# A change to a kernel

A Trainium2 kernel in raw Bass. Each change is traced through the code before it is run; then its result is given, and at the end why.

## The inputs

From the reference program:

~~~python
D_MODEL = 2048
BATCH = 1
SEQ = 256
DEPTH = 2
HEAD_DIM = 128
EPS = 1e-6
DN_QK_HEADS = 8
DN_V_HEADS = 16
DN_DK = 128
DN_DV = 128
DN_CONV = 4
DN_CHUNK = 64
SW_HEADS = 8
SW_PATTERNS = ((128, 1), (512, 4), (2048, 16))
SW_GROUPS = 3
SW_BLOCK = 128
ROPE_THETA = 500000.0
ROPE_DIM = HEAD_DIM // 4
SC_WIDTH = 3072
SC_CONV = 3
A_Q = DN_QK_HEADS * DN_DK
A_K = DN_QK_HEADS * DN_DK
A_V = DN_V_HEADS * DN_DV
A_Z = A_V
B_Q = SW_GROUPS * SW_HEADS * HEAD_DIM
B_K = SW_HEADS * HEAD_DIM
B_V = SW_HEADS * HEAD_DIM
B_Z = B_V
HYB_IN = A_Q + A_K + A_V + A_Z + 2 * DN_V_HEADS + B_Q + B_K + B_V + B_Z
HYB_MIX = A_V + B_V
N_EVEN = (DEPTH + 1) // 2
N_ODD = DEPTH // 2
DEPTH_2 = 1
SSM_WIDTH = D_MODEL // 2
SSM_GROUP = 16
SSM_GROUPS = SSM_WIDTH // SSM_GROUP
SSM_STATE = 64
DT_MIN = 0.001
DT_MAX = 0.1
ATTN_HEADS = 8
ATTN_WIDTH = ATTN_HEADS * HEAD_DIM
MOBA_BLOCK = 256
MOBA_TOPK = 3
Q_BLOCK = 128
REL_BUCKETS = 32
REL_MAX_DIST = 128
D_FF = 4 * D_MODEL
N_MOD = 6
NEG_INF = -1e30
def setup_inputs(seed=0):
    out = dict(first_inputs(seed))
    for name, value in second_inputs(seed + 1).items():
        if name != "x":
            out[name + "_2"] = value
    return out
def setup_inputs(seed=0):
    import zlib
    import numpy as np
    out = dict(_drawn_inputs(seed))
    spreads = {}
    factors = {'rel_bias_2': 3.609,
     'norm_mix_g_2': 8.0,
     'ssm_a_re_2': 64.0,
     'ssm_a_im_2': 64.0,
     'ssm_log_dt_2': 64.0,
     'ssm_b_re_2': 64.0,
     'ssm_b_im_2': 64.0,
     'ssm_c_re_2': 64.0,
     'ssm_c_im_2': 64.0,
     'w_glu_2': 2.712,
     'b_glu_2': 61.92,
     'norm_mlp_g_2': 6.132,
     'norm_final_g_2': 7.811}
    for name, (base, spread) in spreads.items():
        noise = np.random.default_rng([zlib.crc32(name.encode()), seed]).standard_normal(out[name].shape)
        drawn = base * np.exp(spread * noise) if base else spread * noise
        out[name] = __import__('jax').numpy.asarray(drawn.astype(out[name].dtype))
    for name, factor in factors.items():
        out[name] = (out[name] * factor).astype(out[name].dtype)
    return out
~~~

## The kernel

This version passes the check below. Parts that the changes do not touch are left out, as marked.

~~~python
import math
import numpy as np
import concourse.bass as bass
from concourse import mybir
P = 128
T = 256
D = 2048
KC = D // P
EPS = 1e-6
NEG = -1e30
F32 = mybir.dt.float32
F32R = mybir.dt.float32r
# ... lines 13 to 18 left out
PATTERNS = 3
# ... lines 20 to 23 left out
FF_QUARTERS = 4
DK_SCALE = float(P) ** -0.5
SLAB_K = 2
SLAB_N = 4
# ... lines 28 to 35 stand in the diff
N_HYB = QK_HEADS * HYB_GROUPS_PER_HEAD
OUT_A_K, OUT_B_K = 16, 8
# ... lines 38 to 63 left out
HYC, HYC_N = offsets(HYB_CONST_WIDTHS)
LTC, LTC_N = offsets(LATE_CONST_WIDTHS)
def wait(eng, sem, value):
    if isinstance(value, int) and value <= 0:
        return
    eng.wait_ge(sem, value)
def program(nc, stack, ins, out_d):
    base0 = 16512
    top = [base0]
    named = [0]
    def place(name, shape, dt=F32):
        n = 4
        for s in shape[1:]:
            n *= s
        n = (n + 31) // 32 * 32
        t = nc.alloc_sbuf_tensor_at(name, list(shape), dt, offset=top[0])
        top[0] += n
        assert top[0] <= 229368, (name, top[0])
        return t
# ... lines 83 to 85 left out
    xs_at = top[0]
    xs = place("xs", [P, KC, 2 * T], F32R)
    tmp = place("tmp", [P, 4, T])
# ... lines 89 to 94 stand in the diff
    rn = place("rn", [P, 8])
    mhalf = place("mhalf", [P, 8])
    dnh = place("dnh", [P, 8])
    hid_at = top[0]
    hid = place("hid", [P, 24, 2 * T], F32R)
    arena = top[0]
# ... lines 101 to 115 left out
    ident, upper, ones = C("ident"), C("upper"), C("ones")
    top[0] = arena + 16384
    nsq0 = place("nsq0", [P, 4, T])
    nyb0 = place("nyb0", [P, 4, T])
    assert top[0] <= x_at
    top[0] = arena
    hyc = place("hyc", [P, HYC_N])
# ... lines 123 to 158 left out
    Sb = place("Sb", [P, PATTERNS, 384])
    Pb = place("Pb", [P, 384])
# ... lines 161 to 165 left out
    smx = place("smx", [P, 8])
    osb, sqo = AT, Dm
    yh = kb
    wab_at = nc.alloc_sbuf_tensor_at("wab", [P, KC, 32], F32, offset=wab_off)
# ... lines 170 to 177 stand in the diff
    pc = place("pc", [P, 4, 2 + T])
    yv = place("yv", [P, 4, T])
    sth = place("sth", [P, 4, T])
    sc_end = top[0]
    top[0] = x_at - 4 * (4 * SLAB + 512)
    ada_at = top[0]
# ... lines 184 to 191 stand in the diff
    def L(name):
# ... lines 193 to 204 stand in the diff
    sB = place("sB", [P, SSM_GROUPS, 16])
# ... lines 206 to 208 left out
    assert top[0] <= x_at, (top[0], x_at)
    top[0] = hid_at
# ... lines 211 to 217 left out
    top[0] = hid_at + 24 * 2 * T * 4
# ... lines 219 to 231 left out
    top[0] = second
    att = place("att", [P, 24, T])
    btab = place("btab", [P, 8, 256])
    assert top[0] <= x_at, (top[0], x_at)
    top[0] = hid_at + 24 * 2 * T * 4
# ... lines 237 to 243 left out
    toep = place("toep", [P, 8, 256])
    assert top[0] <= hid_at + 32 * 2 * T * 4
    top[0] = second
    sg = place("sg", [P, 4, T])
    mt = place("mt", [P, 4, T])
    macc = place("macc", [P, 4, T])
    assert top[0] <= ada_at
    fx = nc.alloc_sbuf_tensor_at("fx", [P, 4, T], F32, offset=second)
    def sem(name):
        return stack.enter_context(nc.semaphore(name))
    G = [stack.enter_context(nc.psum_tensor(f"gemm{n}", [P, 512], F32)) for n in range(4)]
    ps0, ps1, ps2, ps3 = [stack.enter_context(nc.psum_tensor(f"side{n}", [P, 512], F32)) for n in range(4)]
    stash = nc.dram_tensor("stash", (8, P, 4 * T), F32).ap()
    bias_dram = nc.dram_tensor("bias_scratch", (8, 512), F32).ap()
    raw_in = [sem(f"raw_in{n}") for n in range(RING)]
    ada_in = [sem(f"ada_in{n}") for n in range(ADA_RING)]
    hi_ready = sem("hi_ready")
    lo_ready = [sem(f"lo_ready{n}") for n in range(RING)]
# ... lines 262 to 268 stand in the diff
    dve_step, act_step, pool_step = sem("dve_step"), sem("act_step"), sem("pool_step")
    setup = sem("setup")
    Z = {}
    def S(name):
        if name not in Z:
            Z[name] = sem(name)
        return Z[name]
    def wait_lo(eng, q, slot):
        wait(eng, lo_ready[slot], q + 1)
    def walk(q0, nslabs, split, hook=None, slot0=0, pool=POOL_REST, after=None):
        for sl in range(nslabs):
            nxt = sl + AHEAD
            split(q0 + nxt // RING, nxt % RING, pool if after is None or nxt < nslabs else after)
            if hook is not None:
                hook(slot0 + 2 * sl)
                hook(slot0 + 2 * sl + 1)
    Q_OUTA = N_HYB * 2
    Q_OUTB = Q_OUTA + 4 * OUT_A_K // 8
    Q_SC = Q_OUTB + 4 * OUT_B_K // 8
    Q_SCOUT = Q_SC + 24 * 2
    Q_U = Q_SCOUT + 4 * 3
# ... lines 290 to 302 left out
    G_MRG = G_QKV + 2
    G_WO = G_MRG + 12
# ... lines 305 to 311 stand in the diff
    GATE_PE, GATE_ACT = {33: 0, 39: 1}, {18: 0, 35: 1, 37: 2, 41: 3}
# ... lines 313 to 319 left out
    A_SCOUT = 12
# ... lines 321 to 327 stand in the diff
        return ap.unsqueeze(1).to_broadcast([P, 4, ap.shape[1]])
# ... lines 329 to 345 stand in the diff
        def ada(g, m):
            if not (isinstance(g, int) and g == 0 and m < ADA_RING):
                sp.wait_ge(S("ada_used"), 8 * g + m - ADA_RING + 1)
            sp.dma_start(araw[:, m % ADA_RING, :], ins["ada"][8 * g + m]).then_inc(ada_in[m % ADA_RING], 16)
        def quads(q0, n, g, at, first=0):
            for sl in range(first, 4 * n):
# ... lines 352 to 354 left out
        sp.wait_ge(S("first_done"), 1)
# ... lines 356 to 363 left out
        sp.wait_ge(S("t_lo"), B_HEADS)
# ... lines 365 to 367 left out
        with sp.Fori(1, 4) as i:
            quads(Q_MRG + 4 * i, 4, A_MRG + i, ADA_2)
        with sp.Fori(0, 4) as i:
            quads(Q_WO + 2 * i, 2, A_WO + i, ADA_1)
        with sp.Fori(Q_FF, Q_END + 1) as q:
# ... lines 373 to 381 stand in the diff
        def group(g, q0, nslabs, rhs, ready, hook=None, slot0=0):
            for sl in range(nslabs):
                q, slot = q0 + sl // RING, sl % RING
                wait(pe, hi_ready, 4 * q + slot + 1)
                wait_lo(pe, q, slot)
                ready(sl)
                for n in range(SLAB_N):
                    if sl == 0:
                        wait(pe, bank_freed, 4 * g + n - 3)
                    for k in range(SLAB_K):
                        xk = rhs(sl * SLAB_K + k)
                        at = (k * SLAB_N + n) * P
                        first = sl == 0 and k == 0
                        last = sl == nslabs - 1 and k == SLAB_K - 1
                        mm(G[n][:, :], wh[:, slot, at:at + P], xk, start=first, stop=False,
                           skip_group_check=True)
                        op = mm(G[n][:, T:2 * T], wl[:, slot, at:at + P], xk[:, 0:T], start=False, stop=last,
                                skip_group_check=True)
# ... lines 400 to 403 left out
                    if hook is not None and n % 2 == 1:
                        hook(slot0 + 2 * sl + n // 2)
        def xs_of(k):
            return xs[:, k, :]
        def xs_wait(m):
            def ready(sl):
                if sl % 2 == 0:
# ... lines 411 to 425 stand in the diff
            op.then_inc(norm_bc, 1)
        def gates(step):
            if step == 0:
                pe.wait_ge(S("gate_dve"), 1)
                for c in range(2):
                    for k in range(KC):
# ... lines 432 to 542 left out
        def attn(k, it):
# ... lines 544 to 567 left out
            elif k == 6:
                pe.wait_ge(S("b_p"), it + 1)
# ... lines 570 to 572 left out
            elif k == 7:
                pe.wait_ge(S("b_pt"), it + 1)
                mm(ps3[:, 0:T], vnat[:, 0:P], PT[:, 0:T], start=True, stop=False, skip_group_check=True)
                mm(ps3[:, P:T], vnat[:, P:T], PT[:, T:T + P], start=False, stop=True,
                   skip_group_check=True).then_inc(S("bp_o"), 1)
        def heads(it):
            def hook(slot):
                if slot in DELTA_AT:
                    delta(DELTA_AT[slot], it)
# ... lines 582 to 592 stand in the diff
        def hid_of(chunks):
            return lambda k: hid[:, chunks[k], :]
        def outa_ready(sl):
            wait(pe, S("ya_lo"), 6)
            wait(pe, S("yb_lo"), 4)
        for gi in range(3):
            group(G_OUTA + gi, Q_OUTA + 2 * gi, 8, hid_of(outa_chunks), outa_ready, heads(7), 16 * gi)
        group(G_OUTA + 3, Q_OUTA + 6, 8, hid_of(outa_chunks), outa_ready)
        def outb_ready(sl):
            wait(pe, S("ya_lo"), 8)
            wait(pe, S("yb_lo"), 8)
# ... lines 604 to 616 left out
        def sc_ready(sl):
            if sl % 2 == 0:
                wait(pe, S("sc_lo"), sl // 2 + 1)
# ... lines 620 to 624 left out
        with pe.Fori(0, 2) as i:
            group(G_U + i, Q_U + 2 * i, 8, xs_of, xs_wait(2))
        def ssm(j):
            def hook(slot):
# ... lines 629 to 683 left out
        def att_in(sl):
            wait(pe, S("t_lo"), B_HEADS)
# ... lines 686 to 690 left out
        def mrg_ready(sl):
            if sl % 2 == 0:
                wait(pe, S("mrg_lo"), sl // 2 + 1)
# ... lines 694 to 697 left out
        with pe.Fori(0, FF_QUARTERS) as c:
            with pe.Fori(0, 4) as i:
                group(G_FF + 8 * c + i, Q_FF + 16 * c + 2 * i, 8, xs_of, xs_wait(3))
# ... lines 701 to 707 left out
    def _(act):
        A = nc.scalar.activation
        steps = [0]
        def link(op):
            steps[0] += 1
            op.then_inc(act_step, 1)
            act.wait_ge(act_step, steps[0])
        def restart():
            act.sem_clear(act_step)
            steps[0] = 0
        def split(q, slot, _):
            act.wait_ge(raw_in[slot], 16 * (q + 1))
            if not (isinstance(q, int) and q == 0):
                act.wait_ge(slab_used, 4 * q + slot - 3)
            A(wh[:, slot, :], raw[:, slot, :], ACT.Copy).then_inc(hi_ready, 1)
        def evac(g, q_end):
            for n in range(SLAB_N):
# ... lines 725 to 727 left out
                    act.wait_ge(slab_used, 4 * q_end)
# ... lines 729 to 741 stand in the diff
                if shift_of(n) is None:
                    A(o, y[:, :, :], ACT.Copy).then_inc(norm_hi, 1)
                else:
                    for j in range(4):
                        k = 4 * q + j
# ... lines 747 to 757 stand in the diff
                A(gt[:, 1, :], gt[:, 0, :], ACT.Exp, scale=-1.0).then_inc(S("gate_act"), 1)
# ... lines 759 to 767 left out
        def conv(slot, h):
# ... lines 769 to 771 left out
            elif slot == 30:
                act.wait_ge(S("d_silu"), h + 1)
                A(sqq[:, 0:2, :], qkv[:, 0:2, :], ACT.Square).then_inc(S("d_sq"), 1)
        def delta(s, it):
# ... lines 776 to 804 left out
            elif s == 26:
                act.wait_ge(S("p_o"), it + 1)
                A(osb[:, :, :], ps1[:, :], ACT.Copy)
                A(sqo[:, :, :], ps1[:, :], ACT.Square).then_inc(S("a_o"), 1)
# ... lines 809 to 812 left out
        def attn(k, it):
# ... lines 814 to 819 left out
            elif k == 5:
                act.wait_ge(S("b_mx"), it + 1)
                A(Sb[:, :, 0:P], Sb[:, :, 0:P], ACT.Exp, bias=smx[:, 0:1], accum_out=smx[:, 2:3])
                A(Sb[:, :, P:3 * P], Sb[:, :, P:3 * P], ACT.Exp, bias=smx[:, 1:2],
                  accum_out=smx[:, 3:4]).then_inc(S("ba_e"), 1)
# ... lines 825 to 830 left out
        def heads(it):
            def hook(slot):
                if slot in DELTA_AT:
                    delta(DELTA_AT[slot], it)
                if slot in ATTN_AT:
                    attn(ATTN_AT[slot], it)
# ... lines 837 to 843 stand in the diff
            conv(slot, 0)
        def both(h):
            before = heads(h - 1)
            def hook(slot):
                before(slot)
                conv(slot, h)
            return hook
        hyb(0, first_head)
# ... lines 852 to 858 stand in the diff
                act.dma_start(x[:], ins["x"]).then_inc(loads["xback"], 16)
            evac(G_OUTA + gi, Q_OUTA + 2 * gi + 2)
        with act.Fori(0, 4) as i:
            walk(Q_OUTB + i, 4, split)
# ... lines 863 to 865 left out
        with act.Fori(0, N_SC_ITER) as j:
# ... lines 867 to 870 left out
            A(sth[:, :, :], cc[:, :, :], ACT.Tanh, scale=0.5).then_inc(S("sca_t"), 1)
            act.wait_ge(S("sc_y"), j + 1)
            A(hid[:, bass.ds(4 * j, 4), 0:T], yv[:, :, :], ACT.Copy).then_inc(S("sc_hi"), 1)
# ... lines 874 to 877 left out
        A(trg[:, 4, :], trg[:, 4, :], ACT.Sin).then_inc(S("s_act"), 1)
# ... lines 879 to 885 stand in the diff
        act.dma_start(bb1[:], ins["b1"]).then_inc(loads["second"], 16)
        act.dma_start(bb2[:], ins["b2"]).then_inc(loads["second"], 16)
        act.dma_start(sC[:], ins["c12"]).then_inc(loads["second"], 16)
        act.dma_start(rel_sb[:], ins["rel"]).then_inc(loads["stash"], 16)
        with act.Fori(0, 2) as i:
            walk(Q_U + 2 * i, 8, split)
            evac(G_U + i, Q_U + 2 * i + 2)
        def ssm(j):
            def hook(slot):
                if slot == 0:
                    A(bs[:, 0, :], bb1[:, bass.ds(j * P, P)], ACT.Copy)
                    A(bs[:, 1, :], bb2[:, bass.ds(j * P, P)], ACT.Copy).then_inc(S("m_bs"), 1)
# ... lines 898 to 904 left out
        with act.Fori(0, SSM_CHUNKS) as j:
# ... lines 906 to 908 left out
            act.dma_start(stash[j], stage[:, :, :]).then_inc(loads["stash"], 16)
# ... lines 910 to 922 left out
        act.wait_ge(loads["stash"], 16 * 9)
        act.wait_ge(S("glu_lo"), 2)
        for n in range(4):
            act.dma_start(att[:, 4 * n:4 * n + 4, :], stash[n]).then_inc(loads["att"], 16)
# ... lines 927 to 931 left out
        act.wait_ge(loads["bias"], 16)
        for h in range(B_HEADS):
            act.dma_start(toep[:, h, :], bass.AP(tensor=bias_dram.tensor, offset=512 * h, ap=[[1, P], [1, 256]])
                          ).then_inc(loads["toep"], 16)
        with act.Fori(0, B_HEADS) as h:
            act.wait_ge(bank_freed, 4 * (G_QKV + 2))
            act.wait_ge(loads["att"], 64)
            A(qvs[:, 0, :], att[:, 3 * h, :], ACT.Copy, scale=DK_SCALE)
            A(qvs[:, 1, :], att[:, 3 * h + 2, :], ACT.Copy).then_inc(S("t_qv"), 1)
# ... lines 941 to 950 left out
        with act.Fori(0, 4) as i:
            for gi, n, q in ((0, 4, 0), (1, 8, 1), (2, 4, 3)):
                def first_gate(slot):
                    if gi == 1 and slot == 2:
                        act.dma_start(macc[:, :, :], stash[4 + i]).then_inc(loads["gate"], 16)
                walk(Q_MRG + 4 * i + q, n, split, first_gate)
                evac(G_MRG + 3 * i + gi, Q_MRG + 4 * i + q + n // 4)
                if gi == 1:
                    act.wait_ge(bank_freed, 4 * (G_MRG + 3 * i + gi) + 4)
                    A(sg[:, :, :], sg[:, :, :], ACT.Tanh, scale=0.5)
                    act.wait_ge(loads["gate"], 16 * i + 16)
                    A(macc[:, :, :], macc[:, :, :], ACT.Tanh, scale=0.5).then_inc(S("mg_t"), 1)
            act.wait_ge(S("mrg"), i + 1)
            A(hid2[:, bass.ds(16 + 4 * i, 4), 0:T], macc[:, :, :], ACT.Copy).then_inc(S("mrg_hi"), 1)
# ... lines 965 to 968 left out
        with act.Fori(0, FF_QUARTERS) as c:
            with act.Fori(0, 4) as i:
                walk(Q_FF + 16 * c + 2 * i, 8, split)
                evac(G_FF + 8 * c + i, Q_FF + 16 * c + 2 * i + 2)
                act.wait_ge(S("ff"), 4 * c + i + 1)
                A(hid2[:, bass.ds(4 * i, 4), 0:T], mt[:, :, :], ACT.Copy).then_inc(S("ff_hi"), 1)
# ... lines 975 to 981 stand in the diff
            if slot not in mine:
                return
            pool.wait_ge(hi_ready, 4 * q + slot + 1)
            if not (isinstance(q, int) and q == 0):
                pool.wait_ge(slab_used, 4 * q + slot - 3)
            nc.gpsimd.tensor_tensor(wl[:, slot, :], raw[:, slot, :], wh[:, slot, :].bitcast(F32),
                                    ALU.subtract).then_inc(lo_ready[slot], 1)
        def norm(n):
            pool.wait_ge(norm_var, n + 1)
            nc.gpsimd.tensor_tensor(rn[:, 0:2], nrm[:, 0:2], mhalf[:, 0:2], ALU.pow).then_inc(norm_rn, 1)
        def heads(it):
            def hook(slot):
                s = DELTA_AT.get(slot)
                if s == 0:
                    nc.gpsimd.tensor_copy(gsel[:, :], gcum_g(it))
                    pool.wait_ge(S("d_nrm"), it + 1)
                    nc.gpsimd.tensor_tensor(rn[:, 0:4], nrm[:, 0:4], mhalf[:, 0:4], ALU.pow
                                            ).then_inc(S("l_rn"), 1)
                elif s == 27:
                    pool.wait_ge(S("d_onrm"), it + 1)
                    nc.gpsimd.tensor_tensor(rn[:, 4:8], nrm[:, 4:8], mhalf[:, 4:8], ALU.pow
                                            ).then_inc(S("l_orn"), 1)
            return hook
        def gcum_g(it):
            return gnat[:, bass.ds(2 * it, 2), :]
# ... lines 1007 to 1022 stand in the diff
        norm(1)
        with pool.Fori(0, 48) as i:
            walk(Q_SC + i, 4, split)
        with pool.Fori(0, 12) as i:
# ... lines 1027 to 1034 stand in the diff
                    return
                g = TABLE_AT[slot]
                bc, bsn = (t[:, bass.ds(8 * j + g, 1), :].rearrange("p o a -> p (o a)").unsqueeze(2)
                           .to_broadcast([P, 16, 16]) for t in (cA, sA))
                sc_, ssn = (t[:, bass.ds(8 * j + g, 1), :].to_broadcast([P, 16, 16]) for t in (cB, sB))
# ... lines 1040 to 1063 left out
    def _(dve):
        tt, ts, stt = nc.vector.tensor_tensor, nc.vector.tensor_scalar, nc.vector.scalar_tensor_tensor
        steps = [0]
        def link(op):
            steps[0] += 1
            op.then_inc(dve_step, 1)
            dve.wait_ge(dve_step, steps[0])
        def restart():
            dve.sem_clear(dve_step)
            steps[0] = 0
        def split(q, slot, pools):
            if slot in pools:
                return
            dve.wait_ge(hi_ready, 4 * q + slot + 1)
            if not (isinstance(q, int) and q == 0):
                dve.wait_ge(slab_used, 4 * q + slot - 3)
            tt(wl[:, slot, :], raw[:, slot, :], wh[:, slot, :].bitcast(F32), ALU.subtract).then_inc(lo_ready[slot], 1)
        def add(g, n, out):
            dve.wait_ge(tmp_ready, 4 * g + n + 1)
            tt(out, G[n][:, 0:T], tmp[:, n, :], ALU.add).then_inc(bank_freed, 1)
        def added(g):
# ... lines 1085 to 1093 stand in the diff
                if m is None:
                    for j in range(4):
# ... lines 1096 to 1101 stand in the diff
                    k = 4 * q + j
                    op = stt(y[:, j, :], x[:, k, :], w[:, k:k + 1], ps1[:, 0:T], ALU.mult, ALU.mult)
                op.then_inc(norm_y, 1)
                dve.wait_ge(norm_y, 4 * m + q + 1)
                dve.wait_ge(norm_hi, 4 * m + q + 1)
                hi = xs[:, 4 * q:4 * q + 4, 0:T]
                lo = xs[:, 4 * q:4 * q + 4, T:2 * T]
                if shift_of(n) is None:
                    op = low(lo, y[:, :, :], hi)
                else:
                    for j in range(4):
                        k = 4 * q + j
                        op = stt(lo[:, j, :], y[:, j, :], shift_of(n)[:, k:k + 1], hi[:, j, :].bitcast(F32),
# ... lines 1115 to 1122 stand in the diff
        def ch(row):
# ... lines 1124 to 1126 left out
        def gates(step):
# ... lines 1128 to 1137 left out
            elif step == 2:
                dve.wait_ge(S("gate_act"), 4)
                ts(gt[:, 3, :], gt[:, 3, :], 1.0, None, ALU.add).then_inc(S("gate_dve"), 1)
# ... lines 1141 to 1176 left out
        def delta(s, it):
# ... lines 1178 to 1229 left out
            elif s == 27:
                dve.wait_ge(S("p_osum"), it + 1)
                ts(nrm[:, 4:8], ps2[:, 0:4], 1.0 / P, EPS, ALU.mult, ALU.add).then_inc(S("d_onrm"), 1)
# ... lines 1233 to 1241 left out
        def attn(k, it):
# ... lines 1243 to 1253 left out
            elif k in (3, 4, 5):
# ... lines 1255 to 1262 left out
                stt(Sb[:, sel[0], sel[1]], pv, DK_SCALE, m[:, sel[0], sel[1]], ALU.mult, ALU.add
                    ).then_inc(S("b_s"), 1)
                if k == 5:
                    dve.wait_ge(S("b_s"), 3 * it + 3)
# ... lines 1267 to 1280 stand in the diff
                dve.wait_ge(S("yb"), it + 1)
                dve.wait_ge(S("yb_hi"), it + 1)
                low(hid[:, 16 + it, T:2 * T], yb[:, :], hid[:, 16 + it, 0:T]).then_inc(S("yb_lo"), 1)
        def heads(it):
            def hook(slot):
                if slot in DELTA_AT:
                    delta(DELTA_AT[slot], it)
                if slot in ATTN_AT:
                    attn(ATTN_AT[slot], it)
# ... lines 1290 to 1296 stand in the diff
                           (zz[:, n, :] if n < 2 else bb[:, n - 2, :]) if gi == 1 else bb[:, n + 2, :])
# ... lines 1298 to 1301 left out
        def both(h):
            before = heads(h - 1)
            def hook(slot):
                before(slot)
# ... lines 1306 to 1323 stand in the diff
            for n in range(4):
                add(G_OUTB + i, n, uu[:, n, :])
            added(G_OUTB + i)
            dve.wait_ge(loads["xback"], 16)
            k4 = bass.ds(4 * i, 4)
# ... lines 1329 to 1334 stand in the diff
        link(ts(cact[:, :], cact[:, :], 0.5, None, ALU.mult))
        norm(1, 1, V("norm1"))
# ... lines 1337 to 1348 left out
        def beside(g, at, first=0):
            def hook(slot):
# ... lines 1351 to 1353 left out
        def ada_out(g):
            dve.wait_ge(S("ada_sum"), g + 1)
            tt(mod[:, bass.ds(4 * g, 4)], ps2[:, 0:4], V("b_ada", 4 * g, 4), ALU.add).then_inc(S("ada_mod"), 1)
        with dve.Fori(0, N_SC_ITER) as j:
            restart()
            for gi in range(4):
# ... lines 1360 to 1377 left out
                elif gi == 3:
                    dve.wait_ge(S("sca_t"), j + 1)
                    link(stt(cc[:, :, :], sth[:, :, :], 1.0, cc[:, :, :], ALU.add, ALU.mult))
                    stt(yv[:, :, :], yv[:, :, :], 0.5, cc[:, :, :], ALU.mult, ALU.mult).then_inc(S("sc_y"), 1)
# ... lines 1382 to 1402 left out
        ts(R[4], R[3], 0.5, None, ALU.mult).then_inc(S("s_dve"), 1)
# ... lines 1404 to 1419 left out
        link(tt(R[2], R[7], are, ALU.mult))
# ... lines 1421 to 1426 stand in the diff
            for n in range(4):
                add(G_SCOUT + i, n, uu[:, n, :])
# ... lines 1429 to 1434 stand in the diff
        norm(2, None, V("final1"), x_ready)
        dve.wait_ge(x_ready, 12)
        link(stt(norm_g[:, :], mod[:, 16:32], 1.0, V("mix"), ALU.add, ALU.mult))
        norm(3, 2, norm_g)
        link(ts(bgh[:, :], V("b_glu"), 0.5, None, ALU.mult))
        dve.wait_ge(xs_ready, 12)
        ts(mhalf[:, 0:1], mhalf[:, 0:1], 1.0, None, ALU.mult).then_inc(S("first_done"), 1)
# ... lines 1442 to 1464 left out
        def constants(step):
            if step == 0:
                for cP, sP in ((cB, sB), (cA, sA)):
                    nc.vector.memset(cP[:, :, 0:1], 1.0)
                    link(nc.vector.memset(sP[:, :, 0:1], 0.0))
                double(cB, sB, 1)
            elif step < 8:
                double(*((cB, sB) if step < 4 else (cA, sA)), 1 << step % 4)
            elif step == 8:
                dve.wait_ge(loads["second"], 64)
                link(ts(R[5], R[2], sgn, None, ALU.mult))
                link(ts(R[7], R[1], nsgn, None, ALU.mult))
                link(tt(T0, b1v, wide(R[1]), ALU.mult))
            elif step == 9:
                link(tt(T1, b2v, wide(R[5]), ALU.mult))
                link(tt(T0, T0, T1, ALU.add))
            elif step == 10:
                link(tt(T1, b2v, wide(R[7]), ALU.mult))
                link(tt(b2v, b1v, wide(R[2]), ALU.mult))
            elif step == 11:
                link(tt(b2v, b2v, T1, ALU.add))
                link(nc.vector.tensor_copy(b1v, T0))
            elif step == 12:
                link(ts(sC[:, 0, :, :], sC[:, 0, :, :], nsgn, None, ALU.mult))
                link(ts(sC[:, 1, :, :], sC[:, 1, :, :], -1.0, None, ALU.mult))
            elif step == 13:
                nc.vector.memset(cpad[:, :, :], 0.0).then_inc(S("s_dve"), 1)
                nc.vector.memset(rr[:, :], 0.0).then_inc(S("s_dve"), 1)
# ... lines 1493 to 1499 stand in the diff
            def hook(slot):
                if slot == 0:
                    dve.wait_ge(S("mp_bt"), j + 1)
                    for w in range(2):
                        op = tt(lb[:, w, :, :], ps0[:, w * P:(w + 1) * P].unsqueeze(1).to_broadcast([P, 8, P]),
# ... lines 1505 to 1522 left out
        with dve.Fori(0, SSM_CHUNKS) as j:
            restart()
            walk(Q_MIX + 2 * j, 8, split, ssm(j))
            dve.wait_ge(loads["stash"], 16 * j + 16)
# ... lines 1527 to 1536 left out
            ts(uT[:, j, :], yt[:, :], 0.5, None, ALU.mult).then_inc(S("m_yg"), 1)
# ... lines 1538 to 1557 left out
        tt(bvec[:, :], ps0[0:8, :], L("negrow")[0:8, :], ALU.add).then_inc(S("t_set"), 1)
# ... lines 1559 to 1562 left out
        with dve.Fori(0, B_HEADS) as h:
# ... lines 1564 to 1573 left out
            ts(mSb[:, P:3 * P], mSb[:, P:3 * P], msm[:, 5:6], None, ALU.mult).then_inc(S("t_p"), 1)
# ... lines 1575 to 1579 left out
        with dve.Fori(0, 4) as i:
            restart()
            for gi, n, q in ((0, 4, 0), (1, 8, 1), (2, 4, 3)):
# ... lines 1583 to 1592 left out
                elif gi == 2:
                    link(tt(mt[:, :, :], mt[:, :, :], sg[:, :, :], ALU.mult))
                    tt(macc[:, :, :], macc[:, :, :], mt[:, :, :], ALU.add).then_inc(S("mrg"), 1)
                    dve.wait_ge(S("mrg"), i + 1)
                    dve.wait_ge(S("mrg_hi"), i + 1)
# ... lines 1598 to 1604 stand in the diff
            for n in range(4):
                xk = x[:, 4 * i + n, :]
# ... lines 1607 to 1622 stand in the diff
                for n in range(4):
                    add(g, n, fx[:, n, :])
                added(g)
                stt(mt[:, :, :], fx[:, :, :], 0.0, fx[:, :, :], ALU.max, ALU.mult).then_inc(S("ff"), 1)
                dve.wait_ge(S("ff"), 4 * c + i + 1)
                dve.wait_ge(S("ff_hi"), 4 * c + i + 1)
# ... lines 1629 to 1636 stand in the diff
    out[:a.shape[0]] = a
    return out
def constant_tables():
# ... lines 1640 to 1665 left out
    hyc = {
# ... lines 1667 to 1678 left out
    top = (i < 64)
# ... lines 1680 to 1697 left out
def lay_out(i):
    f = {k: np.asarray(v) for k, v in i.items()}
    hyb = f["hyb_w_in"][0]
# ... lines 1701 to 1745 left out
    cst, hyc, ltc = constant_tables()
# ... lines 1747 to 1758 left out
def kernel(**inputs):
# ... lines 1760 to 1764 left out
    ins = {n: nc.dram_tensor(f"in_{n}", a.shape, F32, kind="ExternalInput").ap() for n, a in arrays.items()}
# ... lines 1766 to 1771 left out
~~~

## The check

Each version is built for the chip and then run in the instruction-level simulator with its race detector on. The run must end, and the outputs must be finite and agree with the reference within bounds. A version can fail by a data race, a semaphore race, a deadlock, NaN or inf, wrong values, a read of memory that it has not written, or a refusal by the build. The simulator fills memory that was never written with NaN and refuses most reads of bytes that still belong to an earlier tile. The race detector takes semaphore waits and drains, with what follows from them, as order. Queue order serves between TensorE's matmuls and transposes, except in the row-tile case below; on another engine it does not order a compute instruction's write after an earlier compute instruction's read, whatever the distance. It also counts as data races, when nothing orders them, two engines on one PSUM bank and 32-partition quadrant, reads included; two matmuls from different row tiles of one tiling mode into one bank and quadrant; and two Pool instructions in which different Q7 cores both read or both write the same 16 partitions, the cores being counted from each operand's start partition. A wait on an engine's compute instruction covers its earlier compute instructions. Most reads of SBUF or PSUM bytes last written under another tensor's name are refused, padding included.

## Change 1, to the kernel above

~~~diff
--- before.py
+++ after.py
@@ -28,8 +28,7 @@
 SLAB = SLAB_K * SLAB_N * P
 RING = 4
 AHEAD = 3
-POOL_HYB = (0, 1, 2, 3)
-POOL_SC = (1, 2, 3)
+POOL_ALL = (0, 1, 2, 3)
 POOL_REST = (1, 3)
 KSLABS = KC // SLAB_K
 HYB_GROUPS_PER_HEAD = 3
@@ -89,6 +88,7 @@
     vec = place("vec", [P, VEC_N])
     cst = place("cst", [P, CST_N])
     mod = place("mod", [P, 96])
+    norm_g = place("norm_g", [P, KC])
     cact = place("cact", [P, KC])
     cth = place("cth", [P, KC])
     nrm = place("nrm", [P, 8])
@@ -170,8 +170,6 @@
     wabh = nc.alloc_sbuf_tensor_at("wabh", [P, KC, 32], F32R, offset=wab_off + 2048)
     wabl = nc.alloc_sbuf_tensor_at("wabl", [P, KC, 32], F32R, offset=wab_off + 4096)
     top[0] = arena
-    nsq = place("nsq", [P, 4, T])
-    nyb = place("nyb", [P, 4, T])
     top[0] = arena
     cc = place("cc", [P, 4, T])
     uu = place("uu", [P, 4, T])
@@ -184,8 +182,8 @@
     araw = place("araw", [P, ADA_RING, SLAB])
     aacc = place("aacc", [P, 512])
     assert sc_end <= ada_at and top[0] <= x_at
+    nyb_end = sc_end
     top[0] = arena2
-    norm_g = place("norm_g", [P, KC])
     ltc = place("ltc", [P, LTC_N])
     rel_sb = place("rel_sb", [32, 8])
     bgh = place("bgh", [P, 8])
@@ -193,12 +191,9 @@
         at, w = LTC[name]
         return ltc[:, at:at + w]
     second = top[0]
-    nsq2 = place("nsq2", [P, 4, T])
-    nyb2 = place("nyb2", [P, 4, T])
-    top[0] = second
     trg = place("trg", [P, 8, SSM_GROUPS])
     mag = place("mag", [P, SSM_GROUPS])
-    assert sc_end <= second
+    assert nyb_end <= second
     ssm_at = top[0]
     uT = place("uT", [P, SSM_CHUNKS, T])
     cB = place("cB", [P, SSM_GROUPS, 16])
@@ -262,7 +257,7 @@
     slab_used = sem("slab_used")
     bank_ready, bank_freed = sem("bank_ready"), sem("bank_freed")
     tmp_ready = sem("tmp_ready")
-    loads = {n: sem("in_" + n) for n in ("first", "second", "xback", "toep", "bias", "stash", "att", "gate")}
+    loads = {n: sem("in_" + n) for n in ("x", "hyb", "first", "second", "xback", "toep", "bias", "stash", "att", "gate")}
     x_ready = sem("x_ready")
     norm_sq, norm_sum, norm_var, norm_rn, norm_bc = (sem("norm_" + n) for n in ("sq", "sum", "var", "rn", "bc"))
     norm_y, norm_hi, xs_ready = sem("norm_y"), sem("norm_hi"), sem("xs_ready")
@@ -305,7 +300,7 @@
     G_FF = G_WO + 4
     assert Q_END * 4 == ins["stream"].shape[0] - RING
     DELTA_AT = {1 + int(s * 1.55): s for s in range(29)}
-    ATTN_AT = {3 + 4 * k: k for k in range(8)}
+    ATTN_AT = {**{3 + 4 * k: k for k in range(8)}, 25: 8}
     outa_chunks = list(range(0, 12)) + list(range(16, 20))
     outb_chunks = list(range(12, 16)) + list(range(20, 24))
     TAP_AT = {17: 0, 19: 1, 21: 2, 23: 3}
@@ -321,7 +316,8 @@
     A_MRG = A_SCOUT + 4
     A_WO = A_MRG + 4
     X_READY = {0: 0, 1: 4, 2: 8, 3: 12, 4: 16, 5: 32}
-    norm_bufs = {0: (nsq0, nyb0), 1: (nsq, nyb), 2: (nsq, nyb), 3: (nsq, nyb), 4: (nsq2, nyb2), 5: (nsq2, nyb2)}
+    SQ_BEFORE = {0: 0, 1: 4, 2: 8, 3: 12, 4: 16, 5: 20 + 4 * (FF_QUARTERS - 1)}
+    norm_bufs = {0: (nsq0, nyb0), 1: (cc, sth), 2: (cc, sth), 3: (cc, sth), 4: (macc, mt), 5: (macc, mt)}
     def shift_of(n):
         return {3: mod[:, 0:16], 4: mod[:, 48:64]}.get(n)
     def four(ap):
@@ -329,17 +325,17 @@
     block = stack.enter_context(nc.Block())
     @block.sync
     def _(sp):
-        sp.dma_start(x[:], ins["x"]).then_inc(loads["first"], 16)
+        sp.dma_start(x[:], ins["x"]).then_inc(loads["x"], 16)
         sp.dma_start(vec[:], ins["vec"]).then_inc(loads["first"], 16)
         sp.dma_start(cst[:], ins["cst"]).then_inc(loads["first"], 16)
-        sp.dma_start(hyc[:], ins["hyc"]).then_inc(loads["first"], 16)
-        sp.dma_start(wab_at[:], ins["wab"]).then_inc(loads["first"], 16)
         def slab(q, slot):
             if not (isinstance(q, int) and q == 0):
                 wait_lo(sp, q - 1, slot)
             sp.dma_start(raw[:, slot, :], ins["stream"][4 * q + slot]).then_inc(raw_in[slot], 16)
         for slot in range(RING):
             slab(0, slot)
+        sp.dma_start(hyc[:], ins["hyc"]).then_inc(loads["hyb"], 16)
+        sp.dma_start(wab_at[:], ins["wab"]).then_inc(loads["hyb"], 16)
         with sp.Fori(1, Q_SC) as q:
             for slot in range(RING):
                 slab(q, slot)
@@ -373,9 +369,10 @@
             quads(q, 1, 0, {})
         for slot in range(RING):
             sp.wait_ge(raw_in[slot], 16 * (Q_END + 1))
-        sp.wait_ge(S("out_ready"), 4)
-        sp.dma_start(out_d, x[:]).then_inc(S("out_stored"), 16)
-        sp.wait_ge(S("out_stored"), 16)
+        for k in range(4):
+            sp.wait_ge(S("out_ready"), k + 1)
+            sp.dma_start(out_d[:, 4 * k:4 * k + 4, :], x[:, 4 * k:4 * k + 4, :]).then_inc(S("out_stored"), 16)
+        sp.wait_ge(S("out_stored"), 64)
     @block.tensor
     def _(pe):
         mm = nc.tensor.matmul
@@ -411,15 +408,12 @@
                     wait(pe, xs_ready, 4 * m + sl // 2 + 1)
             return ready
         def norm(n):
-            for q in range(4):
-                wait(pe, norm_sq, 4 * n + q + 1)
-                b = norm_bufs[n][0]
-                for j in range(4):
-                    for c in range(2):
-                        op = mm(ps0[:, c:c + 1], b[:, j, c * P:(c + 1) * P], ones[:, 0:1],
-                                start=(q == 0 and j == 0 and c == 0), stop=(q == 3 and j == 3),
-                                skip_group_check=True)
-                op.then_inc(norm_sum, 1)
+            wait(pe, norm_sq, SQ_BEFORE[n] + 4)
+            for j in range(4):
+                for c in range(2):
+                    op = mm(ps0[:, c:c + 1], norm_bufs[n][0][:, j, c * P:(c + 1) * P], ones[:, 0:1],
+                            start=(j == 0 and c == 0), stop=(j == 3), skip_group_check=True)
+            op.then_inc(norm_sum, 1)
             wait(pe, norm_rn, n + 1)
             for c in range(2):
                 op = mm(ps1[:, c * P:(c + 1) * P], rn[:, c:c + 1].to_broadcast([P, P]), ident, start=True, stop=True)
@@ -582,11 +576,12 @@
                 if slot in ATTN_AT:
                     attn(ATTN_AT[slot], it)
             return hook
-        pe.wait_ge(loads["first"], 80)
+        pe.wait_ge(loads["first"], 32)
         pe.wait_ge(setup, 1)
         norm(0)
         for gi in range(3):
             group(gi, 2 * gi, 8, xs_of, xs_wait(0), lambda slot: gates(GATE_PE.get(slot)), 16 * gi)
+        pe.wait_ge(loads["hyb"], 32)
         with pe.Fori(1, QK_HEADS) as h:
             for gi in range(3):
                 group(3 * h + gi, 6 * h + 2 * gi, 8, xs_of, lambda sl: None, heads(h - 1), 16 * gi)
@@ -729,13 +724,12 @@
                 wait(act, bank_freed, 4 * g + n - 3)
                 A(tmp[:, n, :], G[n][:, T:2 * T], ACT.Copy).then_inc(tmp_ready, 1)
         def norm(n, m=None):
-            wait(act, x_ready, X_READY[n])
-            sq, y = norm_bufs[n]
-            for q in range(4):
-                wait(act, norm_sum, 4 * n + q)
-                A(sq[:, :, :], x[:, 4 * q:4 * q + 4, :], ACT.Square).then_inc(norm_sq, 1)
-            if m is None:
-                return
+            y = norm_bufs[n][1]
+            if n == 3:
+                for q in range(4):
+                    wait(act, x_ready, X_READY[2] + q + 1)
+                    wait(act, norm_sq, SQ_BEFORE[3] + q)
+                    A(y[:, :, :], x[:, 4 * q:4 * q + 4, :], ACT.Square).then_inc(S("sq_act"), 1)
             for q in range(4):
                 act.wait_ge(norm_y, 4 * m + q + 1)
                 o = xs[:, 4 * q:4 * q + 4, 0:T]
@@ -747,11 +741,11 @@
                         op = A(o[:, j, :], y[:, j, :], ACT.Identity, bias=shift_of(n)[:, k:k + 1])
                     op.then_inc(norm_hi, 1)
         for slot in range(AHEAD):
-            split(0, slot, POOL_HYB)
-        act.wait_ge(loads["first"], 80)
+            split(0, slot, POOL_ALL)
         norm(0, 0)
         def gates(step):
             if step == 0:
+                act.wait_ge(loads["hyb"], 32)
                 A(wabh[:, :, :], wab_at[:, :, :], ACT.Copy).then_inc(S("gate_act"), 1)
             elif step == 1:
                 act.wait_ge(S("gate_dve"), 2)
@@ -837,7 +831,7 @@
             return hook
         def hyb(h, hook=None):
             for gi in range(3):
-                walk(6 * h + 2 * gi, 8, split, hook, 16 * gi, POOL_HYB)
+                walk(6 * h + 2 * gi, 8, split, hook, 16 * gi, POOL_ALL)
                 evac(3 * h + gi, 6 * h + 2 * gi + 2)
         def first_head(slot):
             gates(GATE_ACT.get(slot))
@@ -852,7 +846,7 @@
         with act.Fori(1, QK_HEADS) as h:
             hyb(h, both(h))
         for gi in range(4):
-            walk(Q_OUTA + 2 * gi, 8, split, heads(7) if gi < 3 else None, 16 * gi, POOL_HYB,
+            walk(Q_OUTA + 2 * gi, 8, split, heads(7) if gi < 3 else None, 16 * gi, POOL_ALL,
                  None if gi < 3 else POOL_REST)
             if gi == 3:
                 act.wait_ge(S("first_done"), 1)
@@ -879,7 +873,6 @@
         with act.Fori(0, 4) as i:
             walk(Q_SCOUT + 3 * i, 12, split)
             evac(G_SCOUT + i, Q_SCOUT + 3 * i + 3)
-        norm(2)
         norm(3, 2)
         act.wait_ge(S("first_done"), 2)
         act.dma_start(ltc[:], ins["ltc"]).then_inc(loads["second"], 16)
@@ -975,7 +968,6 @@
             with act.Fori(0, 4) as i:
                 walk(Q_FF + 16 * c + 8 + 2 * i, 8, split)
                 evac(G_FF + 8 * c + 4 + i, Q_FF + 16 * c + 8 + 2 * i + 2)
-        norm(5)
     @block.gpsimd
     def _(pool):
         def split(q, slot, mine):
@@ -1007,16 +999,16 @@
         nc.gpsimd.memset(mhalf[:, :], -0.5).then_inc(S("l_half"), 1)
         pool.wait_ge(S("l_half"), 1)
         for slot in range(AHEAD):
-            split(0, slot, POOL_HYB)
+            split(0, slot, POOL_ALL)
         norm(0)
         for gi in range(3):
-            walk(2 * gi, 8, split, pool=POOL_HYB)
+            walk(2 * gi, 8, split, pool=POOL_ALL)
         pool.wait_ge(S("gate_pe"), 2)
         with pool.Fori(1, QK_HEADS) as h:
             for gi in range(3):
-                walk(6 * h + 2 * gi, 8, split, heads(h - 1), 16 * gi, POOL_HYB)
+                walk(6 * h + 2 * gi, 8, split, heads(h - 1), 16 * gi, POOL_ALL)
         for gi in range(4):
-            walk(Q_OUTA + 2 * gi, 8, split, heads(7) if gi < 3 else None, 16 * gi, POOL_HYB,
+            walk(Q_OUTA + 2 * gi, 8, split, heads(7) if gi < 3 else None, 16 * gi, POOL_ALL,
                  None if gi < 3 else POOL_REST)
         with pool.Fori(0, 4) as i:
             walk(Q_OUTB + i, 4, split)
@@ -1027,8 +1019,8 @@
             walk(Q_SCOUT + i, 4, split)
         norm(2)
         norm(3)
-        with pool.Fori(0, 4) as i:
-            walk(Q_U + i, 4, split)
+        for i in range(2):
+            walk(Q_U + 2 * i, 8, split, pool=POOL_ALL)
         def tables(j):
             def hook(slot):
                 if slot not in TABLE_AT:
@@ -1085,9 +1077,20 @@
             dve.wait_ge(bank_freed, 4 * g + 4)
         def low(out, y, hi):
             return tt(out, y, hi.bitcast(F32), ALU.subtract)
+        def square_in(n, x4, count):
+            acc, sq = norm_bufs[n]
+            link(tt(sq[:, :, :], x4, x4, ALU.mult))
+            tt(acc[:, :, :], acc[:, :, :], sq[:, :, :], ALU.add).then_inc(norm_sq, 1)
+            dve.wait_ge(norm_sq, count)
         def norm(n, m, w, into=None):
-            sq, y = norm_bufs[n]
-            dve.wait_ge(norm_sum, 4 * n + 4)
+            acc, y = norm_bufs[n]
+            dve.wait_ge(norm_sum, n + 1)
+            if n == 2:
+                link(nc.vector.memset(acc[:, :, :], 0.0))
+            def squares(q):
+                dve.wait_ge(S("sq_act"), q + 1)
+                tt(acc[:, :, :], acc[:, :, :], y[:, :, :], ALU.add).then_inc(norm_sq, 1)
+                dve.wait_ge(norm_sq, SQ_BEFORE[3] + q + 1)
             ts(nrm[:, 0:2], ps0[:, 0:2], 1.0 / D, EPS, ALU.mult, ALU.add).then_inc(norm_var, 1)
             dve.wait_ge(norm_bc, n + 1)
             for q in range(4):
@@ -1096,6 +1099,10 @@
                         k = 4 * q + j
                         op = stt(x[:, k, :], x[:, k, :], w[:, k:k + 1], ps1[:, 0:T], ALU.mult, ALU.mult)
                     op.then_inc(into, 1)
+                    if n == 2 and q >= 1:
+                        squares(q - 1)
+                    if n == 2 and q == 3:
+                        squares(3)
                     continue
                 wait(dve, xs_ready, 4 * m + q)
                 for j in range(4):
@@ -1115,8 +1122,12 @@
                                  ALU.add, ALU.subtract)
                 op.then_inc(xs_ready, 1)
         for slot in range(AHEAD):
-            split(0, slot, POOL_HYB)
-        dve.wait_ge(loads["first"], 80)
+            split(0, slot, POOL_ALL)
+        link(nc.vector.memset(nsq0[:, :, :], 0.0))
+        dve.wait_ge(loads["x"], 16)
+        for q in range(4):
+            square_in(0, x[:, 4 * q:4 * q + 4, :], q + 1)
+        dve.wait_ge(loads["first"], 32)
         ts(dnh[:, 0:1], V("dn_norm"), 0.5, None, ALU.mult).then_inc(setup, 1)
         norm(0, 0, V("norm0"))
         link(nc.vector.memset(cb[:, :, :], 0.0))
@@ -1267,14 +1278,15 @@
                     nc.vector.tensor_reduce(smx[:, 0:1], Sb[:, :, 0:P], AX.XY, ALU.max, negate=True)
                     nc.vector.tensor_reduce(smx[:, 1:2], Sb[:, :, P:3 * P], AX.XY, ALU.max, negate=True
                                             ).then_inc(S("b_mx"), 1)
-                    dve.wait_ge(S("ba_e"), it + 1)
-                    nc.vector.reciprocal(smx[:, 4:6], smx[:, 2:4])
-                    tt(Pb[:, :], Sb[:, 0, :], Sb[:, 1, :], ALU.add).then_inc(S("b_p2"), 1)
-                    dve.wait_ge(S("b_p2"), 2 * it + 1)
-                    tt(Pb[:, :], Pb[:, :], Sb[:, 2, :], ALU.add).then_inc(S("b_p2"), 1)
-                    dve.wait_ge(S("b_p2"), 2 * it + 2)
-                    ts(Pb[:, 0:P], Pb[:, 0:P], smx[:, 4:5], None, ALU.mult)
-                    ts(Pb[:, P:3 * P], Pb[:, P:3 * P], smx[:, 5:6], None, ALU.mult).then_inc(S("b_p"), 1)
+            elif k == 8:
+                dve.wait_ge(S("ba_e"), it + 1)
+                nc.vector.reciprocal(smx[:, 4:6], smx[:, 2:4])
+                tt(Pb[:, :], Sb[:, 0, :], Sb[:, 1, :], ALU.add).then_inc(S("b_p2"), 1)
+                dve.wait_ge(S("b_p2"), 2 * it + 1)
+                tt(Pb[:, :], Pb[:, :], Sb[:, 2, :], ALU.add).then_inc(S("b_p2"), 1)
+                dve.wait_ge(S("b_p2"), 2 * it + 2)
+                ts(Pb[:, 0:P], Pb[:, 0:P], smx[:, 4:5], None, ALU.mult)
+                ts(Pb[:, P:3 * P], Pb[:, P:3 * P], smx[:, 5:6], None, ALU.mult).then_inc(S("b_p"), 1)
             elif k == 7:
                 dve.wait_ge(S("bp_o"), it + 1)
                 stt(yb[:, :], ps3[:, 0:T], 0.5, bzs[:, :], ALU.mult, ALU.mult).then_inc(S("yb"), 1)
@@ -1290,7 +1302,7 @@
             return hook
         def hyb(h, hook=None):
             for gi in range(3):
-                walk(6 * h + 2 * gi, 8, split, hook, 16 * gi, POOL_HYB)
+                walk(6 * h + 2 * gi, 8, split, hook, 16 * gi, POOL_ALL)
                 g = 3 * h + gi
                 for n in range(4):
                     out = (cb[:, n, 4:4 + T] if gi == 0 else
@@ -1306,18 +1318,20 @@
                 conv(slot, h)
             return hook
         hyb(0, first_head)
+        dve.wait_ge(loads["hyb"], 32)
         with dve.Fori(1, QK_HEADS) as h:
             restart()
             hyb(h, both(h))
         restart()
         for gi in range(4):
-            walk(Q_OUTA + 2 * gi, 8, split, heads(7) if gi < 3 else None, 16 * gi, POOL_HYB,
+            walk(Q_OUTA + 2 * gi, 8, split, heads(7) if gi < 3 else None, 16 * gi, POOL_ALL,
                  None if gi < 3 else POOL_REST)
             if gi == 3:
                 dve.wait_ge(S("ya_lo"), 8)
                 ts(smx[:, 0:1], smx[:, 0:1], 0.0, None, ALU.mult).then_inc(S("first_done"), 1)
             for n in range(4):
                 add(G_OUTA + gi, n, xacc[:, 4 * gi + n, :])
+        link(nc.vector.memset(cc[:, :, :], 0.0))
         with dve.Fori(0, 4) as i:
             restart()
             walk(Q_OUTB + i, 4, split)
@@ -1329,6 +1343,7 @@
             link(tt(uu[:, :, :], uu[:, :, :], xacc[:, k4, :], ALU.add))
             tt(x[:, k4, :], x[:, k4, :], uu[:, :, :], ALU.add).then_inc(x_ready, 1)
             dve.wait_ge(x_ready, i + 1)
+            square_in(1, x[:, k4, :], SQ_BEFORE[1] + i + 1)
         restart()
         dve.wait_ge(S("ca_t"), 1)
         link(stt(cact[:, :], cth[:, :], 1.0, V("c"), ALU.add, ALU.mult))
@@ -1421,6 +1436,8 @@
         link(tt(R[5], R[5], aim, ALU.mult))
         link(tt(R[2], R[2], R[5], ALU.subtract))
         link(tt(R[2], R[2], R[0], ALU.mult))
+        restart()
+        link(nc.vector.memset(cc[:, :, :], 0.0))
         with dve.Fori(0, 4) as i:
             restart()
             walk(Q_SCOUT + 3 * i, 12, split, beside(A_SCOUT + i, ADA_3))
@@ -1429,6 +1446,7 @@
             added(G_SCOUT + i)
             tt(x[:, bass.ds(4 * i, 4), :], x[:, bass.ds(4 * i, 4), :], uu[:, :, :], ALU.add).then_inc(x_ready, 1)
             dve.wait_ge(x_ready, i + 5)
+            square_in(2, x[:, bass.ds(4 * i, 4), :], SQ_BEFORE[2] + i + 1)
             ada_out(A_SCOUT + i)
         restart()
         dve.wait_ge(S("ada_mod"), A_MRG)
@@ -1493,7 +1511,8 @@
                 nc.vector.memset(crs[:, 0, :, :], 0.0).then_inc(S("m_tab"), 2)
                 dve.wait_ge(S("m_tab"), 2)
         for i in range(2):
-            walk(Q_U + 2 * i, 8, split, lambda slot: constants(8 * i + slot // 2) if slot % 2 == 0 else None)
+            walk(Q_U + 2 * i, 8, split, lambda slot: constants(8 * i + slot // 2) if slot % 2 == 0 else None,
+                 pool=POOL_ALL)
             for n in range(4):
                 add(G_U + i, n, uT[:, 4 * i + n, :])
         def ssm(j):
@@ -1598,7 +1617,7 @@
                     o = hid2[:, bass.ds(16 + 4 * i, 4), :]
                     low(o[:, :, T:2 * T], macc[:, :, :], o[:, :, 0:T]).then_inc(S("mrg_lo"), 1)
             ada_out(A_MRG + i)
-        def gated_add(g, i, gate, before):
+        def gated_add(g, i, gate, before, n, count):
             for n in range(4):
                 add(g, n, fx[:, n, :])
             added(g)
@@ -1607,16 +1626,21 @@
                 op = stt(xk, fx[:, n, :], mod[:, bass.ds(gate + 4 * i + n, 1)], xk, ALU.mult, ALU.add)
             op.then_inc(x_ready, 1)
             dve.wait_ge(x_ready, before + 1)
+            square_in(n, x[:, bass.ds(4 * i, 4), :], count)
+        dve.wait_ge(S("mrg_lo"), 4)
+        link(nc.vector.memset(macc[:, :, :], 0.0))
         with dve.Fori(0, 4) as i:
             restart()
             walk(Q_WO + 2 * i, 8, split, beside(A_WO + i, ADA_1))
-            gated_add(G_WO + i, i, 32, X_READY[3] + i)
+            gated_add(G_WO + i, i, 32, X_READY[3] + i, 4, SQ_BEFORE[4] + i + 1)
             ada_out(A_WO + i)
         restart()
         dve.wait_ge(S("ada_mod"), ADA_GROUPS)
         link(stt(norm_g[:, :], mod[:, 64:80], 1.0, V("mlp"), ALU.add, ALU.mult))
         norm(4, 3, norm_g)
         with dve.Fori(0, FF_QUARTERS) as c:
+            restart()
+            link(nc.vector.memset(macc[:, :, :], 0.0))
             with dve.Fori(0, 4) as i:
                 walk(Q_FF + 16 * c + 2 * i, 8, split)
                 g = G_FF + 8 * c + i
@@ -1629,8 +1653,9 @@
                 o = hid2[:, bass.ds(4 * i, 4), :]
                 low(o[:, :, T:2 * T], mt[:, :, :], o[:, :, 0:T]).then_inc(S("ff_lo"), 1)
             with dve.Fori(0, 4) as i:
+                restart()
                 walk(Q_FF + 16 * c + 8 + 2 * i, 8, split)
-                gated_add(G_FF + 8 * c + 4 + i, i, 80, X_READY[4] + 4 * c + i)
+                gated_add(G_FF + 8 * c + 4 + i, i, 80, X_READY[4] + 4 * c + i, 5, 21 + 4 * c + i)
         norm(5, None, V("final2"), S("out_ready"))
 def _pad_cols(a, n=P):
     out = np.zeros((n, a.shape[1]), np.float32)
~~~

### Trace

1. Hunks in order.
- `POOL_HYB`/`POOL_SC` become `POOL_ALL`.
- `norm_g` moves from `arena2` to the early area (64 bytes).
- `nsq`, `nyb`, `nsq2`, `nyb2` go; the assert uses `nyb_end = sc_end`.
- Load semaphores `x` and `hyb` are added.
- `ATTN_AT` gains slot 25 as k=8.
- `SQ_BEFORE` and new `norm_bufs` appear: (cc, sth) for norms 1 to 3, (macc, mt) for 4 and 5.
- SP splits the loads and stores the output in four parts.
- PE norm sums one accumulated tile.
- ACT norm loses its squares except for n=3 (`sq_act`).
- Pool and DVE take `POOL_ALL` in the U phase.
- DVE gains `square_in`, `squares` and memsets of the accumulator, and moves the softmax tail to k=8.

2. Counts of `norm_sq`. `square_in` increments once per quarter: norm 0 gives 1 to 4, OUTB 5 to 8, SCOUT 9 to 12, `squares` 13 to 16, WO 17 to 20, FF `21 + 4 * c + i` gives 21 to 36. PE waits `SQ_BEFORE[n] + 4`: 4, 8, 12, 16, 20, and 20+12+4 = 36. All agree. `norm_sum` is now one per norm, and DVE waits `n + 1`.

3. Norm 0. Are the inputs there? DVE clears `nsq0` through `link`, waits `loads["x"]` 16, squares into `nyb0` through `link`, adds, and waits `norm_sq`. So trip q=1 overwrites `nyb0` only after the read of trip 0 is complete. PE needs `ones` and `ident`: it waits `first` at 32, which is exactly vec plus cst. DVE waits 32 before `V("dn_norm")`. ACT touches only y and xs, behind `norm_y`.

4. Does anything read `hyc` or `wab` too early in head 0? ACT waits `hyb` 32 at gate step 0, before reading `wab_at`. PE gates wait `gate_dve`. DVE's gate 0 body is left out; a subtraction of `wabh` has to follow `gate_act`, behind ACT's wait. `hyc` comes from `constant_tables()`, which takes no weights, so head 0's convolution taps should not live there, though that code is also unseen. From head 1 on, PE and DVE both wait 32, and ACT has waited already.

5. Attention, k=8. The slots are k=5 at 23, k=8 at 25, k=6 at 27. DVE posts `b_mx` at 23, ACT's Exp follows at its 23, DVE waits `ba_e` at 25, PE waits `b_p` at 27. DVE's `delta` at 25 is s=16, and PE reaches its own slot 25 before 27, so no cycle shows. The operands are those of the old block; reciprocal is covered by the wait on `b_p2`, the later DVE instruction. The next head's reductions into `smx` follow the `ba_e` wait.

6. Norm 1 on cc and sth. `cc` starts at `arena`, under `hyc`; is a head still reading? The memset follows the adds of OUTA group 3, whose `tmp_ready` comes from ACT after its `heads(7)`, fed by PE after its own. DVE also waits `ya_lo` 8. Those paths cover `sth` at arena+16416 too. The place of `xacc` is left out; it must outlive the heads, since it is filled from OUTA group 0, so overlap with the arena is not suggested. In the loop, `restart()` clears `dve_step` only after every link has been waited on. In trip i=0 the square link follows `x_ready`, and the count is 5; trip 3 gives 8. ACT's later Tanh write into `sth` follows DVE steps that come after `norm_hi` and the `low` reads.

7. Norm 2. `memset(cc)` before SCOUT: the last reads of `cc` were ACT's Tanh (DVE waited `sca_t`) and the stt behind `sc_y`. Later linked DVE instructions cover the stt. Trips reach counts 9 to 12, `x_ready` 5 to 8.

8. Norm 3 interleaved. DVE waits `norm_sum` 3, so PE has finished with `cc`, then clears it through `link`. q=0: x quarter 0 scaled, `x_ready` 9. ACT waits `x_ready` 9 and `norm_sq` 12, and writes the square into `sth`. q=1: DVE scales, then `squares(0)` waits `sq_act` 1, adds, `norm_sq` 13. ACT's next square waits `norm_sq` 13, so `sth` is free. q=3 runs `squares(2)` and `squares(3)`, reaching 16. ACT never waits on something behind DVE's wait, so no deadlock. Then norm 3 writes `sth` as y, after DVE's wait of 16 and all `sq_act`. PE rewrites `ps1` only after `norm_rn` 4, which follows DVE's reads of `ps1`.

9. Does `bgh` under `arena2` lie on `sth`? `link(ts(bgh...))` is issued before `xs_ready` 12 is waited on, and the last `stt` into `lo` reads `sth`. The position of `arena2` and `LTC_N` are left out. `bgh` is the last 32 bytes below `second`, and the assert puts `sc_end <= second`, so overlap needs a margin under 32 bytes. `ltc` itself is loaded after `first_done` 2, past `xs_ready` 12. `norm_g`, written before norm 3, is out of the area now. This stays a small open risk.

10. Norms 4 and 5. `macc` is cleared after `mrg_lo` 4, thus after the last `low` read, and after `mrg_hi`. `fx` shares `sg`'s place, not `mt` or `macc`. In FF each c clears `macc`, so only c=3 remains, which is the final x; the earlier squares are discarded. `mt` is written as relu squared, copied by ACT (`ff_hi` waited) and read by `low`. The square then overwrites it: the adds ahead need PE's second-half group, whose `hid2` readiness lines are left out but must wait `ff_lo` for the low half. The next c's stt into `mt` follows the `norm_sq` wait. Each inner loop restarts, so link counts match.

11. U phase splits. SCOUT prefetches U slabs 0 to 2 with `POOL_REST` on both engines. U then uses `POOL_ALL` on both, including the three slabs ahead. A switch of slot 0 from DVE to Pool is ordered by `slab_used`, which PE posts after `wait_lo`.

12. Output. SP waits `out_ready` k+1 and stores disjoint quarters; 4 x 16 = 64. DVE's later writes touch other quarters. Removing ACT's norms 2 and 5 removes only squares, which nothing else awaits.

13. New operands: tensor_tensor on SBUF fp32 with both inputs on partitions 0 to 127, one quadrant start, as the Trainium skill's VectorE page asks. PE's accumulation into `ps0` starts once and then overwrites or adds by the bits, matching the PSUM page's shared-bank form.

14. Weighing: every printed path closes. The riskiest new access is ACT's square into `sth` between DVE reads, closed by `wait(act, norm_sq, SQ_BEFORE[3] + q)`. What remains is unseen layout (`bgh`, `xacc`), which would give a data race or wrong values. The forecast is a pass.

Verdict before the run: it passes the check (chance of passing: 82 in 100).

### Result

The version read memory that it had not written, or went out of bounds.

~~~text
RuntimeError: Attempt to read data for sbuf tensor cc_113 (id: 70) accessed memory that's potentially conflicting with
  - hid2_65 (line 101, 
~~~

## Trying a fix

The message says that a read of `cc` meets bytes that may conflict with `hid2`; the rest is cut. Step 10 takes norms 4 and 5 to square into `macc`, but `gated_add` takes a parameter `n` and then runs `for n in range(4)` twice. Python leaves `n` at 3, so `square_in(n, ...)` takes `norm_bufs[3]`, which is `(cc, sth)`, in both WO and FF. `hid2` likely starts at `hid_at`; its chunks of 2048 bytes then put chunks 24 and 25 on the 4096 bytes of `cc` at `arena`, and MRG writes them at i=2. WO's first accumulation then reads `cc` there. The change's new parameter set it off. The index must survive both loops; renaming the parameter does so for both callers. No other printed function reuses its norm index as a loop variable.

~~~diff
--- before.py
+++ after.py
@@ -1618,5 +1618,5 @@
                     low(o[:, :, T:2 * T], macc[:, :, :], o[:, :, 0:T]).then_inc(S("mrg_lo"), 1)
             ada_out(A_MRG + i)
-        def gated_add(g, i, gate, before, n, count):
+        def gated_add(g, i, gate, before, m, count):
             for n in range(4):
                 add(g, n, fx[:, n, :])
@@ -1627,5 +1627,5 @@
             op.then_inc(x_ready, 1)
             dve.wait_ge(x_ready, before + 1)
-            square_in(n, x[:, bass.ds(4 * i, 4), :], count)
+            square_in(m, x[:, bass.ds(4 * i, 4), :], count)
         dve.wait_ge(S("mrg_lo"), 4)
         link(nc.vector.memset(macc[:, :, :], 0.0))
~~~

With `m` left alone by the loops, WO squares into `mt` and adds into the cleared `macc`, and FF does the same, which are the tiles that PE reads for norms 4 and 5. No count or address changes. The new risk is that these accesses now run for the first time: `macc` is cleared after `mrg_lo` 4, and later linked DVE steps cover the reads of `mt`. Left-out waits around FF remain a small risk; a pass is likely. Chance of passing: 88 in 100.

The patched version passed the check.

The pass confirms that the misdirected read was the one refused, and that nothing behind it fails the check; the start of `hid2`, guessed as likely from left-out lines, is not shown directly, and the patched version was not run on a chip. The patch cures the fault and gives up nothing of the change. The two edits were tested only together. "No count or address changes" is loose in one point: placements stay, but the squares and sums move to `mt` and `macc`. Three other sentences of the try need mending. Step 10 had the squares go into `mt` and only the sums into `macc`. PE reads only `macc` of the two tiles. In FF the last `low` read of `mt` is covered by the wait on `bank_freed` in `added`, since no linked step stands between that read and the square.

## Why change 1 failed

The check's own rule decides: most reads of SBUF or PSUM bytes last written under another tensor's name are refused, this one included. Before the change `gated_add` looked up no norm buffer, so its loops' `n` harmed nothing.

By the code a chip would be harmed (not run): the add overwrites bytes of `hid2`, chunks 24 and 25 if it starts at `hid_at`, which the later WO groups should read (their operand lines are left out), and `macc` stays zero, so norms 4 and 5 sum zero.

The trace in hindsight. Step 10 went wrong. It took the square to land in `mt` and the sum in `macc` ("The square then overwrites it") from the argument 4 or 5 at the call, without running the function's body. The added line `square_in(n, x[:, bass.ds(4 * i, 4), :], count)` stands after both loops over `n` in the same function. Its "Each inner loop restarts" is also false, though harmless: the first inner loop of FF has no `restart()`, and it needs none because its body has no `link`.

Step 2 recounted `norm_sq` correctly, but the counts travel in `count`, so they could not expose a wrong buffer. Step 14's "every printed path closes" falls with step 10, and so does "What remains is unseen layout", since the wrong lookup stands in printed lines. The riskiest access it named, ACT's square into `sth`, was not the failing one: the patched version leaves it as it was and passes.

To carry over. When a change adds a parameter to a helper that builds instructions, check whether a loop or an assignment in its body rebinds that name before the parameter is read. Then carry the resulting value into the buffer lookup rather than the caller's argument.
